# A change to a kernel

A Trainium2 kernel in raw Bass. Each change is traced through the code before it is run; then its result is given, and at the end why.

## The inputs

From the reference program:

~~~python
D_MODEL = 1024
BATCH = 1
SEQ = 512
DEPTH = 1
HEAD_DIM = 64
DIFF_HEADS = 8
DIFF_VDIM = 2 * HEAD_DIM
NSA_HEADS = 16
NSA_GROUPS = 4
NSA_HPG = NSA_HEADS // NSA_GROUPS
CMP_BLOCK = 32
CMP_STRIDE = 16
CMP_HIDDEN = 256
SEL_BLOCK = 64
SEL_TOP = 16
WINDOW = 512
FORCED_SCORE = 1e4
D_FF = 4 * D_MODEL
ROPE_THETA = 10000.0
EPS = 1e-6
Q_BLOCK = 128
DIFF_QK = DIFF_HEADS * 2 * HEAD_DIM
DIFF_V = DIFF_HEADS * DIFF_VDIM
NSA_Q = NSA_HEADS * HEAD_DIM
NSA_KV = NSA_GROUPS * HEAD_DIM
NSA_GATE = NSA_HEADS * 3
MERGE_GATE = 2 * D_MODEL
COLUMN_SPLITS = (DIFF_QK, DIFF_QK, DIFF_V, NSA_Q, NSA_KV, NSA_KV, NSA_KV, NSA_KV, NSA_KV, NSA_KV, NSA_GATE, MERGE_GATE)
D_IN = DIFF_QK * 2 + DIFF_V + NSA_Q + 6 * NSA_KV + NSA_GATE + MERGE_GATE
DEPTH_2 = 2
N_HEADS_A = D_MODEL // HEAD_DIM
WIDTH_A = N_HEADS_A * HEAD_DIM
N_Q_HEADS_B = D_MODEL // HEAD_DIM
N_KV_HEADS_B = 4
GROUP_B = N_Q_HEADS_B // N_KV_HEADS_B
WIDTH_B = N_Q_HEADS_B * HEAD_DIM
WINDOW_2 = 128
def setup_inputs(seed=0):
    out = dict(first_inputs(seed))
    for name, value in second_inputs(seed + 1).items():
        if name != "x":
            out[name + "_2"] = value
    return out
def setup_inputs(seed=0):
    import zlib
    import numpy as np
    out = dict(_drawn_inputs(seed))
    spreads = {}
    factors = {'ln_mix_g': 3.172,
     'diff_q_norm_g': 5.131,
     'diff_k_norm_g': 6.444,
     'diff_lambda_q1': 8.0,
     'diff_lambda_k2': 3.293,
     'diff_subln_g': 5.649,
     'nsa_q_norm_g': 8.0,
     'nsa_k_norm_g': 8.0,
     'cmp_pos_k': 8.0,
     'cmp_pos_v': 3.539,
     'ln_mlp_g': 3.121,
     'norm_a_g_2': 8.0,
     'b_forget_2': 8.0,
     'qnorm_a_g_2': 8.0,
     'knorm_a_g_2': 8.0,
     'kv_norm_g_2': 8.0,
     'knorm_b_g_2': 8.0,
     'norm_b_g_2': 8.0,
     'qnorm_b_g_2': 8.0,
     'sinks_2': 55.136}
    for name, (base, spread) in spreads.items():
        noise = np.random.default_rng([zlib.crc32(name.encode()), seed]).standard_normal(out[name].shape)
        drawn = base * np.exp(spread * noise) if base else spread * noise
        out[name] = __import__('jax').numpy.asarray(drawn.astype(out[name].dtype))
    for name, factor in factors.items():
        out[name] = (out[name] * factor).astype(out[name].dtype)
    return out
~~~

## The kernel

This version passes the check below. Parts that the changes do not touch are left out, as marked.

~~~python
from contextlib import ExitStack
import concourse.bass as bass
import numpy as np
from concourse import mybir
F32 = mybir.dt.float32
F32R = mybir.dt.float32r
BF16 = mybir.dt.bfloat16
I32 = mybir.dt.int32
ALU = mybir.AluOpType
ACT = mybir.ActivationFunctionType
AX = mybir.AxisListType
P = 128
# ... lines 13 to 33 left out
N_FORGET, N_ANGLE = 18, 10
# ... lines 35 to 40 left out
def plan():
    runs = {}
    runs["diff_in"] = (
        [(f"dq{i}", "w_in", DQ + W * i, 0, 2, "tok", "ht", ("norm", W * i, 8, "dq")) for i in range(2)]
        + [(f"dk{i}", "w_in", DK + W * i, 0, 2, "tok", "ht", ("norm", 1024 + W * i, 8, "dk")) for i in range(2)]
        + [(f"dv{i}", "w_in", DV + W * i, 0, 2, "tok", "ht", ("plain", 2048 + W * i)) for i in range(2)]
        + [(f"mg0{i}", "w_in", MG + W * i, 0, 2, "col", "ht", ("act", "Sigmoid", "mx", i)) for i in range(2)])
    runs["nsa_in"] = (
        [(f"pd{i}", "w_proj_diff", W * i, 0, 2, "col", "ys", ("gate_mul", i)) for i in range(2)]
        + [("kc", "w_in", KC, 0, 2, "tok", "ht", ("plain", 1024))]
        + [(f"nq{i}", "w_in", NQ + W * i, 0, 2, "tok", "ht", ("norm", W * i, 8, "nq")) for i in range(2)]
        + [("ks", "w_in", KS, 0, 2, "tok", "ht", ("norm", 1536, 4, "ks")),
           ("kw", "w_in", KW, 0, 2, "tok", "ht", ("norm", 2048, 4, "kw")),
# ... lines 54 to 63 left out
    runs["fox_in"] = (
        [("fq0", "w_in_a_2", FQ, 0, 2, "tok", "ht", ("norm", 0, 8, "fq")),
         ("fg", "w_in_a_2", FG, 0, 0, "narrow", "ht", ("narrow", 16)),
         ("fq1", "w_in_a_2", FQ + W, 0, 2, "tok", "ht", ("norm", W, 8, "fq"))]
        + [(f"fk{i}", "w_in_a_2", FK + W * i, 0, 2, "tok", "ht", ("norm", 1024 + W * i, 8, "fk")) for i in range(2)]
# ... lines 69 to 71 left out
    runs["swa_in"] = (
        [("skv", "w_kv_2", 0, 0, 2, "tok", "ht", ("norm", 1024, 4, "sk"))]
        + [(f"sq{i}", "w_in_b_2", W * i, 0, 2, "tok", "ht", ("norm", W * i, 8, "sq")) for i in range(2)])
# ... lines 75 to 77 left out
    for name, groups in runs.items():
        out[name] = []
        for n, w, c, r, units, kind, src, then in groups:
# ... lines 81 to 83 left out
            rotated = then[0] == "norm" and then[3] not in ("fq", "fk")
# ... lines 85 to 94 left out
            normed += then[0] == "norm"
# ... lines 96 to 98 left out
class Unit:
# ... lines 100 to 105 left out
    def first(self):
        return isinstance(self.n, int) and self.n < 2
class Attention:
    def __init__(self, name, units, stage=0, banded=False, lead=0, run=None):
# ... lines 110 to 112 left out
        self.lead, self.run, self.steps = lead, run, NT * units
# ... lines 114 to 152 left out
FOX = Attention("fox", 8, lead=1, run="fox_side")
SWA = Attention("swa", 8, banded=True, lead=2, run="swa_side")
def program(nc, I, out):
    RUNS = plan()
    LAST = {a: [g for r in RUNS.values() for g in r if g["by"] == a][-1]["freed"] for a in ("act", "dve")}
    with ExitStack() as ctx:
        KB = 1024
        at = {"ht": 0, "raw": 32, "spl": 48, "qkv": 80, "mx": 128, "y": 144, "sc": 160}
        arena = ctx.enter_context(nc.sbuf_tensor("arena", [P, 188 * KB // 4], F32))
        base = nc.sbuf_base - 188 * KB
        def region(name, where, shape, dt=F32, plus=0):
            return nc.alloc_sbuf_tensor_at(name, [P, *shape], dt, offset=base + at[where] * KB + plus)
# ... lines 165 to 237 left out
        CUMD = nc.dram_tensor("decay_sums", [1, 16 * 3 * S], BF16).ap()
# ... lines 239 to 256 left out
        f_link, f_tr, cum_out, fox_ck0, fox_ck1 = [sem(x) for x in (
            "f_link", "f_tr", "cum_out", "fox_ck0", "fox_ck1")]
# ... lines 259 to 290 left out
        NARROW_2 = [g for g in RUNS["fox_in"] if g["kind"] == "narrow"][0]
# ... lines 292 to 295 left out
        FORGET_BANK = 4 * (RUNS["fox_in"][5]["group"] % 2)
        MEAN_BANK = 4 * (RUNS["nsa_in"][0]["group"] % 2)
        SUB_BANK = 4 - MEAN_BANK
        NEXT_GROUP = [RUNS[r][0]["group"] for r in ("diff_in", "mlp", "fox_in", "swa_in")]
        SIDE = {a.name: RUNS[a.run][0] for a in (FOX, SWA)}
# ... lines 301 to 337 left out
        def _(sp):
            def weights(groups, skip=0, only=None):
                units = [(g, u) for g in groups for u in range(g["units"])][skip:][:only]
# ... lines 341 to 368 left out
            def stage_units(a, pieces):
# ... lines 370 to 375 left out
                def v(m):
                    if not m.first():
# ... lines 378 to 423 left out
            narrow_weights(NARROW_2, used=1)
# ... lines 425 to 430 left out
            weights(RUNS["fox_in"], only=4)
            sp.wait_ge(freed["dve"], RUNS["mlp"][-1]["freed"])
            sp.dma_start(XD, X[:].rearrange("p t n -> p (t n)")).then_inc(x_parked, 16)
            weights(RUNS["fox_in"], skip=4)
            sp.wait_ge(f_link, N_FORGET + 5)
# ... lines 436 to 466 left out
        def _(act):
# ... lines 468 to 487 left out
            def split_hi(n, hold=()):
# ... lines 489 to 491 left out
                for w in hold:
# ... lines 493 to 508 left out
            def evict(g):
# ... lines 510 to 516 left out
                        act.activation(R2[:, b], PS[:, b0 + b], ACT.Relu)\
                           .then_inc(u_relu if b < 3 else freed["act"], 1)
                    for b in range(4):
                        act.wait_ge(u_sq, 4 * g["relus"] + b + 1)
                        act.activation(UU[:, HI, k0 + b], R2[:, b], ACT.Copy).then_inc(u_hi, 1)
                    return
                if then[0] == "mix":
                    for k in range(4 * then[1], 4 * then[1] + 4):
                        act.wait_ge(g_add, k + 1)
                        act.activation(HT[:, HI, k], GG[:, k], ACT.Copy).then_inc(g_hi, 1)
                if g["by"] != "act":
                    return
                if then[0] == "narrow":
                    n = then[1]
                    act.wait_ge(nw_used, 1 if n == 48 else 3)
                    act.activation(NCM[0:n], PS[0:n, b0], ACT.Copy).then_inc(nw_cm, 1)
                    if n == 48:
                        narrow_out(g)
                    return
                act.wait_ge(unit_used, g["unit"] + g["units"])
                if then[0] in ("norm", "plain"):
                    for t in range(NT):
                        last = act.activation(QKV[:, t, then[1]:then[1] + W], PS[:, b0 + t], ACT.Copy)
                    last.then_inc(freed["act"], 1)
                elif then[0] == "act":
                    for b in range(4):
                        last = act.activation(ACC[then[2]][:, 4 * then[3] + b], PS[:, b0 + b],
                                              ACT.Sigmoid if then[1] == "Sigmoid" else ACT.Silu)
                    last.then_inc(freed["act"], 1)
            def narrow_out(g):
                n = g["then"][1]
                src = PS[:, 4 * (g["group"] % 2) + 3].rearrange("p (t n) -> p t n", n=P)[:, :, 0:n]
                act.wait_ge(nw_used, 2 if n == 48 else 4)
                act.activation(GT[:] if n == 48 else FL[:, 0], src, ACT.Sigmoid if n == 48 else ACT.Copy)\
                   .then_inc(freed["act"], 1)
            def root(g):
                if g["then"][0] == "norm":
# ... lines 554 to 560 stand in the diff
                if not primed:
                    for n in (start, start + 1):
                        split_hi(n, hold)
                if first:
                    first()
                for k, g in enumerate(groups):
                    if k in at:
                        at[k]()
                    if k:
                        evict(groups[k - 1])
                        root(groups[k - 1])
# ... lines 572 to 577 stand in the diff
                            act.activation(XN[:, t, 0:W], X[:, t, 0:W], ACT.Square, accum_out=XS[:, 0, t:t + 1])
                if norm:
                    norm_x(norm, groups[-1])
                else:
                    evict(groups[-1])
                    root(groups[-1])
            def norm_x(k, g):
                for t in range(NT):
                    if k == 0:
                        act.wait_ge(x_in[t // 2], 16)
                        act.activation(XN[:, t], X[:, t], ACT.Square, accum_out=XS[:, 1, t:t + 1]).then_inc(x_sq, 1)
                        act.wait_ge(x_sq, t + 1)
                    else:
                        act.wait_ge(*((x_res, (NT - 1) * (k - 1) + t + 1) if t < NT - 1 else (freed["dve"], g["freed"])))
                        act.activation(XN[:, t, W:D], X[:, t, W:D], ACT.Square, accum_out=XS[:, 3, t:t + 1])\
                           .then_inc(x_sq, 1)
                        act.wait_ge(x_ms, NT * (k - 1) + t + 1)
                    act.activation(XS[:, 2, t:t + 1], XS[:, 1, t:t + 1], ACT.Sqrt, bias=EPSC[:], scale=1.0 / D)\
                       .then_inc(x_rt, 1)
                if k == 0:
                    act.wait_ge(ln_in, 16 * 5 + 2)
                for kt in range(KT):
                    act.wait_ge(x_tr, KT * k + kt + 1)
                    act.activation(HT[:, HI, kt], PS[:, bank_of(k, kt)], ACT.Copy,
                                   scale=1.0 if k == 3 else LNG[:, k, kt:kt + 1]).then_inc(x_hi, 1)
            def attend(a):
                s = A[a.name]
                def exps(m, t):
                    idx = NT - 1 - t
                    if idx == 0 and not m.first():
                        act.wait_ge(s["pt_tr"], 4 * (m.n - 1))
                    w = a.width(t) + a.sink
                    for h in range(2):
                        act.wait_ge(s["mx"], 8 * m.n + 2 * idx + h + 1)
                        p = PB[:, m.slot, h, a.offset(t):a.offset(t) + w]
                        last = act.activation(p, PS[:, 2 * (idx % 2) + h, 0:w], ACT.Exp, bias=NM[:, m.slot, h, t:t + 1],
                                              accum_out=LS[:, m.slot, h, t:t + 1])
# ... lines 615 to 623 left out
                def high_qk(m, i):
                    act.wait_ge(s["tk" if i else "tq"], m.n + 1)
                    if i == 0 and not m.first():
# ... lines 627 to 728 left out
            def narrow_hi(i, n):
                act.wait_ge(nw_full, 16 * (i + 1))
                act.wait_ge(nw_zero, i + 1)
                for half in range(2):
                    act.activation(narrow_split(HI, half, n), NW[:, 4 * half:4 * half + 4, 0:n], ACT.Copy)\
                       .then_inc(nw_hi, 1)
# ... lines 735 to 749 left out
                for k in range(KT):
                    act.wait_ge(y_t, k + 1)
                    act.activation(YS[:, HI, k], Y[:, k], ACT.Copy).then_inc(y_hi, 1)
            def hidden(i):
                act.wait_ge(c_hid, i + 1)
                if i:
                    act.wait_ge(c_out, 1)
                act.activation(HID[:].rearrange("p m n -> p (m n)"), PS[:, c_bank(7 if i else 5) + 2 * i, 0:248],
                               ACT.Gelu_apprx_tanh).then_inc(c_gelu, 1)
            def key_root():
                act.wait_ge(c_link, 5)
                act.activation(CS[0:124, 2:3], CS[0:124, 1:2], ACT.Sqrt).then_inc(c_root, 1)
            def compressed():
                hidden(1)
                act.wait_ge(c_tr, 3)
                act.wait_ge(consts, 11)
                for h in range(2):
                    r = slice(HD * h, HD * h + HD)
                    last = act.activation(KBD[r, :, h, 0:N_CMP],
                                          PS[r, 7, 0:124].rearrange("p (g n) -> p g n", n=N_CMP), ACT.Copy)
                last.then_inc(c_kb, 1)
                act.wait_ge(c_out, 2)
                for h in range(2):
                    last = act.activation(KDC[0:124, h], PS[0:124, 6, 0:HD], ACT.Copy)
                last.then_inc(c_kb, 1)
            def compressed_branch():
                act.wait_ge(c_vb, 1)
                for k in range(KT):
                    act.wait_ge(q_tr, k + 1)
                    act.activation(QC[:, k], PS[:, k], ACT.Copy).then_inc(q_kept, 1)
                for g in range(GROUPS):
                    act.wait_ge(q_link, STEP["less", g])
                    act.activation(CP[:, g], CP[:, g], ACT.Exp).then_inc(q_e, 1)
                for g in range(GROUPS):
                    act.wait_ge(q_pt, g + 1)
                    act.activation(PC[:, g], PS[:, 4 + g], ACT.Copy).then_inc(q_pc, 1)
                for k in range(KT):
# ... lines 787 to 793 stand in the diff
                act.wait_ge(lam_d, 2)
                act.activation(LAM[:, 2:4], LAM[:, 0:2], ACT.Exp).then_inc(small_act, 1)
            act.wait_ge(consts, 10)
            norm_x(0, None)
            run(RUNS["diff_in"], at={1: lambdas})
            attend(DIFF)
            sub_norm()
            run(RUNS["nsa_in"], primed=True, at={3: lambda: narrow_hi(0, 48), 5: lambda: hidden(0), 7: key_root})
            compressed()
            compressed_branch()
# ... lines 804 to 810 stand in the diff
                act.activation(ANG[:, 2], ANG[:, 0], ACT.Sin)
                act.activation(ANG[:, 3], ANG[:, 1], ACT.Sin).then_inc(small_act, 1)
            run(RUNS["fox_out"], primed=True, follow=True, at={1: sines}, norm=3)
            run(RUNS["swa_in"], primed=True, follow=True)
            attend_beside(SWA)
            run(RUNS["swa_out"], primed=True)
        @block.vector
        def _(dve):
            def side_lo(n, part):
                dve.wait_ge(hi_done, 8 * n + 4 * part + 4)
                if n not in SIDE_UNITS:
                    dve.tensor_tensor(SPL[:, n % 2, LO, 2 * part:2 * part + 2], RAW[:, n % 2, 2 * part:2 * part + 2],
                                      SPL[:, n % 2, HI, 2 * part:2 * part + 2].bitcast(F32), ALU.subtract)\
                       .then_inc(lo_done, 1)
                    return
                raw, hi, dst = wide(RAW[:, n % 2]), wide(SPL[:, n % 2, HI]), wide(SPL[:, n % 2, LO])
                if n in LN_OF_UNIT:
                    for kt in range(4 * part, 4 * part + 4):
                        last = dve.scalar_tensor_tensor(dst[:, kt], raw[:, kt], LNG[:, LN_OF_UNIT[n], kt:kt + 1],
                                                        hi[:, kt].bitcast(F32), ALU.mult, ALU.subtract)
                else:
                    r = slice(4 * part, 4 * part + 4)
                    last = dve.tensor_tensor(dst[:, r], raw[:, r], hi[:, r].bitcast(F32), ALU.subtract)
                last.then_inc(lo_done, 1)
            def eighth_lo(n, k):
                dve.wait_ge(hi_done, 8 * n + k + 1)
                gain = LNG[:, LN_OF_UNIT[n], k:k + 1] if n in LN_OF_UNIT and n in SIDE_UNITS else 1.0
                last = dve.scalar_tensor_tensor(wide(SPL[:, n % 2, LO])[:, k], wide(RAW[:, n % 2])[:, k], gain,
                                                wide(SPL[:, n % 2, HI])[:, k].bitcast(F32), ALU.mult, ALU.subtract)
                if k % 4 == 3:
                    last.then_inc(lo_done, 1)
            def split_lo(n):
                if n in SIDE_UNITS:
                    side_lo(n, 0)
                    side_lo(n, 1)
                    return
                if n in LN_OF_UNIT:
# ... lines 848 to 880 left out
            def norm_one(g):
                if g["then"][0] != "norm":
# ... lines 883 to 904 left out
            def norm_two(g):
                if g["then"][0] != "norm":
# ... lines 907 to 924 left out
            def evict(g):
                then, b0 = g["then"], 4 * (g["group"] % 2)
                if then[0] == "relu2":
                    k0, n = 4 * then[1], 4 * g["relus"]
                    for b in range(4):
                        if b < 3:
                            dve.wait_ge(u_relu, 3 * g["relus"] + b + 1)
                        else:
                            dve.wait_ge(freed["act"], g["freed"])
                        dve.tensor_tensor(R2[:, b], R2[:, b], R2[:, b], ALU.mult).then_inc(u_sq, 1)
                    for b in range(4):
                        dve.wait_ge(u_hi, n + b + 1)
                        dve.tensor_tensor(UU[:, LO, k0 + b], R2[:, b], UU[:, HI, k0 + b].bitcast(F32),
                                          ALU.subtract).then_inc(u_lo, 1)
                if g["by"] != "dve":
                    return
                dve.wait_ge(unit_used, g["unit"] + g["units"])
                if then[0] == "gate_mul":
                    dve.wait_ge(freed["act"], 8)
                    for b in range(4):
                        k = 4 * then[1] + b
                        last = dve.tensor_tensor(MX[:, k], PS[:, b0 + b], MX[:, k], ALU.mult)
                    last.then_inc(freed["dve"], 1)
                elif then[0] == "mix":
                    dve.wait_ge(freed["act"], RUNS["merge"][1]["freed"])
                    for b in range(4):
                        k = 4 * then[1] + b
                        last = dve.tensor_tensor(GG[:, k], PS[:, b0 + b], GG[:, k], ALU.mult)
                    last.then_inc(freed["dve"], 1)
                    for k in range(4 * then[1], 4 * then[1] + 4):
                        dve.wait_ge(g_hi, k + 1)
                        dve.tensor_tensor(HT[:, LO, k], GG[:, k], HT[:, HI, k].bitcast(F32), ALU.subtract)\
                           .then_inc(g_lo, 1)
                elif then[0] == "residual":
                    x = X[:, :, W * then[1]:W * then[1] + W]
                    if g["weight"] == "w_out":
                        dve.wait_ge(x_in[0], 32)
# ... lines 962 to 968 stand in the diff
                if not primed:
                    for n in (start, start + 1):
                        split_lo(n)
                if first:
                    first()
                for k, g in enumerate(groups):
                    if k in at:
                        at[k]()
                    if k:
                        evict(groups[k - 1])
                        norm_one(groups[k - 1])
                    for u in range(g["units"]):
                        if g["unit"] + u + 2 < end:
# ... lines 982 to 987 stand in the diff
                    norm_x(norm, groups[-1])
                else:
                    evict(groups[-1])
                    norm_one(groups[-1])
                    norm_two(groups[-1])
            def norm_x(k, g):
                def add(t):
                    if k and t < NT:
                        dve.wait_ge(*((x_part, (NT - 1) * (k - 1) + t + 1) if t < NT - 1
                                      else (unit_used, g["unit"] + g["units"])))
                        x = X[:, t, W:D]
                        dve.tensor_tensor(x, PS[:, 4 * (g["group"] % 2) + t], x, ALU.add)\
                           .then_inc(x_res if t < NT - 1 else freed["dve"], 1)
                add(0)
                for t in range(NT):
                    n = NT * k + t + 1
                    add(t + 1)
                    if k:
                        dve.wait_ge(x_sq, n)
                        dve.tensor_tensor(XS[:, 1, t:t + 1], XS[:, 0, t:t + 1], XS[:, 3, t:t + 1], ALU.add)\
                           .then_inc(x_ms, 1)
                    dve.wait_ge(x_rt, n)
                    dve.reciprocal(XS[:, 2, t:t + 1], XS[:, 2, t:t + 1]).then_inc(x_rs, 1)
                    dve.wait_ge(x_rs, n)
                    if k:
                        dve.wait_ge(x_res if t < NT - 1 else freed["dve"],
                                    (NT - 1) * (k - 1) + t + 1 if t < NT - 1 else g["freed"])
                    dve.tensor_scalar(XN[:, t], X[:, t], XS[:, 2, t:t + 1], None, ALU.mult).then_inc(x_n, 1)
                if k == 0:
                    dve.wait_ge(ln_in, 16 * 5 + 2)
                for kt in range(KT):
                    dve.wait_ge(x_hi, KT * k + kt + 1)
                    dve.scalar_tensor_tensor(HT[:, LO, kt], PS[:, bank_of(k, kt)], 1.0 if k == 3 else LNG[:, k, kt:kt + 1],
                                             HT[:, HI, kt].bitcast(F32), ALU.mult, ALU.subtract).then_inc(x_lo, 1)
            def attend(a):
                s = A[a.name]
                def maxima(m, t):
# ... lines 1025 to 1171 left out
            def narrow_lo(i, n):
                for half in range(2):
                    dve.wait_ge(nw_hi, 2 * i + half + 1)
                    dve.tensor_tensor(narrow_split(LO, half, n), NW[:, 4 * half:4 * half + 4, 0:n],
                                      narrow_split(HI, half, n).bitcast(F32), ALU.subtract).then_inc(nw_lo, 1)
# ... lines 1177 to 1189 left out
            def forget():
                then, count = chain(f_link)
                z, e, r, u, p = (FL[:, i] for i in (1, 3, 4, 5, 7))
                dve.wait_ge(freed["act"], NARROW_2["freed"])
# ... lines 1194 to 1207 left out
                assert count[0] == N_FORGET - 1
            def decay_sums():
                dve.wait_ge(f_tr, 1)
                dve.tensor_tensor_scan(CUM[0:16], CZ[0:16], PS[0:16, FORGET_BANK], 0.0, ALU.add, ALU.add).then_inc(f_link, 1)
                left, r = CUM[0:16], slice(0, 16)
                for i in range(3):
                    dve.wait_ge(f_link, N_FORGET + 2 * i)
                    dve.tensor_copy(C3[r, i], left).then_inc(f_link, 1)
                    if i < 2:
                        dve.wait_ge(f_link, N_FORGET + 2 * i + 1)
                        dve.tensor_tensor(CREM[r, i], left, C3[r, i], ALU.subtract).then_inc(f_link, 1)
# ... lines 1219 to 1293 left out
                    elif step == "sum":
                        dve.wait_ge(q_e, g + 1)
                        ins = dve.tensor_reduce(total, rows, AX.X, ALU.add)
                    elif step == "floor":
                        ins = dve.tensor_scalar(floor, total, 1e-30, None, ALU.max)
                    elif step == "rcp":
                        ins = dve.reciprocal(rcp, floor)
                    elif step == "gate":
                        ins = dve.tensor_tensor(by_tile, by_tile, gate[:, g, :, :, 0], ALU.mult)
                    else:
                        ins = dve.tensor_tensor(by_tile, by_tile, CM1[:].unsqueeze(2).to_broadcast([P, NT, 4]), ALU.mult)
                    then(ins)
            def parameters():
                dve.wait_ge(loads, 16 * N_LOADS)
                dve.tensor_copy(CMB[:], CMA[:])
                dve.wait_ge(loads, 16 * N_LOADS)
                for name in QUERY_SETS:
                    k = SETS.index(name)
                    last = dve.tensor_scalar(GAIN[:, k], GAIN[:, k], HD ** -0.5, None, ALU.mult)
                last.then_inc(lam_d, 1)
                dve.tensor_scalar(SUBG[:], SUBG[:], 1.0 - LAMBDA_INIT, None, ALU.mult)
                for i in range(2):
                    last = dve.tensor_tensor_reduce(LAMV[:, 2 * i], LAMV[:, 2 * i], LAMV[:, 2 * i + 1], 1.0, 0.0,
                                                    ALU.mult, ALU.add, LAM[:, i:i + 1])
                last.then_inc(lam_d, 1)
                dve.wait_ge(small_act, 1)
                dve.scalar_tensor_tensor(LAM[:, 0:1], LAM[:, 3:4], -LAMBDA_INIT, LAM[:, 2:3], ALU.add, ALU.subtract)\
                   .then_inc(lam_d, 1)
            dve.wait_ge(ln_in, 16 * 5 + 1)
            dve.tensor_copy(LNG[:].rearrange("p a k -> p (a k)"), PS[:, bank_of(0, KT - 1), 0:5 * KT]).then_inc(ln_in, 1)
            norm_x(0, None)
            run(RUNS["diff_in"], at={1: parameters})
            attend(DIFF)
            sub_norm()
            run(RUNS["nsa_in"], primed=True, at={3: lambda: narrow_lo(0, 48), 4: lambda: inputs(0), 6: lambda: inputs(1), 7: key_norm})
            compressed_branch()
            dve.wait_ge(q_y, KT)
# ... lines 1331 to 1337 stand in the diff
            run(RUNS["swa_in"], primed=True, follow=True)
            attend_beside(SWA)
            run(RUNS["swa_out"], primed=True)
        @block.gpsimd
        def _(pool):
            pool.memset(IDF[:], 0.0).then_inc(consts, 1)
            pool.memset(IDB[:], 0.0).then_inc(consts, 1)
            pool.memset(CAUSAL[:], 0.0).then_inc(consts, 1)
            pool.memset(ID64[:], 0.0)
            pool.memset(BAND64[:], 0.0).then_inc(consts, 1)
            pool.memset(CAUSAL64[:], 0.0).then_inc(consts, 1)
            pool.wait_ge(consts, 5)
            for m in (IDF, IDB):
                pool.affine_select(out=m[:], in_=m[:], compare_op=ALU.not_equal, fill=1.0, base=0,
                                   pattern=[[-1, P]], channel_multiplier=1).then_inc(consts, 1)
            pool.affine_select(out=CAUSAL[:], in_=CAUSAL[:], compare_op=ALU.is_ge, fill=MASKED, base=0,
                               pattern=[[-1, P]], channel_multiplier=1).then_inc(consts, 1)
            pool.memset(ONES[:], 1.0 / P).then_inc(consts, 1)
            pool.memset(EPSC[:], EPS).then_inc(consts, 1)
            pool.memset(KBD[:], 0.0).then_inc(consts, 1)
            pool.memset(ONEB[:], 1.0).then_inc(consts, 1)
            for h in range(2):
                r = slice(HD * h, HD * h + HD)
                pool.wait_ge(consts, 12 + h)
                pool.affine_select(out=ID64[r], in_=ID64[r], compare_op=ALU.not_equal, fill=1.0, base=0,
                                   pattern=[[HD, 2], [-1, P]], channel_multiplier=1)
                pool.affine_select(out=CAUSAL64[r], in_=CAUSAL64[r], compare_op=ALU.is_ge, fill=MASKED, base=0,
                                   pattern=[[HD, 2], [-1, P]], channel_multiplier=1)
                last = pool.affine_select(out=BAND64[r], in_=BAND64[r], compare_op=ALU.is_ge, fill=MASKED, base=-1,
                                          pattern=[[-HD, 2], [1, P]], channel_multiplier=-1)
                last.then_inc(consts, 1)
            pool.wait_ge(consts, 14)
            small = []
            for i, nm in enumerate(("diff_q_norm_g", "diff_k_norm_g", "nsa_q_norm_g")):
                small.append((GAIN[:, i], I[nm][0:1, :].partition_broadcast(P)))
            for b in range(2):
                small.append((GAIN[:, 3 + b], I["nsa_k_norm_g"][0, 1 + b:2 + b, :].partition_broadcast(P)))
# ... lines 1375 to 1397 left out
            def norm_parts(g):
# ... lines 1399 to 1402 left out
                if g["then"][0] != "norm":
# ... lines 1404 to 1423 left out
            def run(groups):
                for g in groups:
                    norm_parts(g)
# ... lines 1427 to 1476 left out
            run(RUNS["diff_in"])
# ... lines 1478 to 1481 left out
            run(RUNS["nsa_in"])
# ... lines 1483 to 1485 left out
            run(RUNS["merge"])
            clear_narrow(RUNS["mlp"][-1])
            run(RUNS["fox_in"])
            attend_beside(FOX)
            run(RUNS["swa_in"])
            attend_beside(SWA)
        @block.tensor
        def _(pe):
# ... lines 1494 to 1511 left out
                    if k % 2 == 0:
                        pe.wait_ge(lo_done, 2 * n + k // 2 + 1)
                    if g["name"] in needs:
                        ready, base = needs[g["name"]]
                        kt = UK * u + k
                        pe.wait_ge(ready, base + (max(kt + 1, 4) if ready is x_lo else kt + 1))
                    for b in range(4):
                        last = product(g, u, k, b)
                last.then_inc(unit_used, 1)
            def bank_free(g):
                for r in RUNS.values():
                    for o in r:
                        if o["group"] == g["group"] - 2 and o["kind"] != "side":
                            pe.wait_ge(freed[o["by"]], o["freed"])
                for a in (FOX, SWA):
                    s, side = A[a.name], SIDE[a.name]["group"]
                    if g["group"] == side + 1:
                        pe.wait_ge(*need(a, "e", a.steps))
                    if g["group"] == side + 2:
                        pe.wait_ge(*need(a, "pt_a", a.steps))
                        pe.wait_ge(*need(a, "pt_b", a.steps))
                        pe.wait_ge(*need(a, "o", a.units))
                        pe.wait_ge(*need(a, "kept", SIDE_TILES))
            def narrow(g, i):
                n, b = g["then"][1], 4 * (g["group"] % 2)
                pe.wait_ge(nw_lo, 2 * i + 2)
                for kt in range(KT):
                    for j, (x, y) in enumerate(((HI, HI), (HI, LO), (LO, HI))):
                        k = P * (kt % 4)
                        last = pe.matmul(PS[:, b], NWS[:, 2 * y + kt // 4, 2560 + k:2560 + k + P], HT[:, x, kt],
                                         start=(kt == 0 and j == 0), stop=(kt == KT - 1 and j == 2))
                last.then_inc(nw_used, 1)
            def narrow_across(g, i):
                n, b = g["then"][1], 4 * (g["group"] % 2)
                pe.wait_ge(nw_cm, i + 1)
                for t in range(NT):
                    last = pe.transpose(PS[:, b + 3, P * t:P * t + n], NCM[0:n, P * t:P * t + P], IDF[0:n, 0:n])
                last.then_inc(nw_used, 1)
# ... lines 1550 to 1556 stand in the diff
                    bank_free(g)
                    if g["kind"] == "narrow":
                        narrow(g, 0 if g["then"][1] == 48 else 1)
                    for u in range(g["units"]):
                        if norm and g is groups[-1] and u == g["units"] - 1:
# ... lines 1562 to 1567 stand in the diff
                s = A[a.name]
                pe.wait_ge(s["e"], 4 * a.units)
                pe.wait_ge(s["mx"], 8 * a.units)
                pe.wait_ge(s["pt_a"], (2 if a.is_diff else 4) * a.units)
                pe.wait_ge(s["pt_b"], (2 if a.is_diff else 4) * a.units)
                pe.wait_ge(s["o"], a.units // 2 if a.is_nsa else a.units)
            def sub_norm():
                for k in range(KT):
                    pe.wait_ge(y_sq, k + 1)
                    for t in range(NT):
                        n = NT * k + t
                        last = pe.matmul(PS[:, MEAN_BANK, n:n + 1], TS[:, k % 2, P * t:P * t + P], ONES[:, 0:1],
                                         start=True, stop=True)
                    last.then_inc(y_mean, 1)
                pe.wait_ge(y_ri, 1)
                pe.transpose(PS[0:NT * KT, MEAN_BANK + 1, 0:P], SS[:], IDF[:]).then_inc(y_mean, 1)
                pe.wait_ge(y_ri, 2)
                for k in range(KT):
                    if k >= 4:
                        pe.wait_ge(y_t, k - 3)
                    for t in range(NT):
                        n = NT * k + t
                        last = pe.matmul(PS[:, SUB_BANK + k % 4, P * t:P * t + P],
                                         IDF[0:NT * KT, n:n + 1].to_broadcast([NT * KT, P]), RR8[0:NT * KT],
                                         start=True, stop=True)
                    last.then_inc(y_mean, 1)
            def tokens_across(i):
                kc = RUNS["nsa_in"][2]
                pe.wait_ge(freed["act"], kc["freed"])
                if i:
                    pe.wait_ge(freed["act"], RUNS["nsa_in"][4]["freed"])
                for g in range(GROUPS):
                    b = c_bank(6 if i else 4) + g
                    src = QKV[:, :, 1024 + 256 * i + HD * g:1024 + 256 * i + HD * g + HD]
                    for t in range(NT):
                        n = P - (t == NT - 1)
                        pe.transpose(PS[0:HD, b, P * t + 1:P * t + 1 + n], src[0:n, t], IDF[0:n, 0:n])
# ... lines 1605 to 1789 left out
            def attend_beside(a):
# ... lines 1791 to 1876 left out
                def side(k, first, end):
                    n, cols = g["unit"] + k // 2, slice(P * (k % 2), P * (k % 2) + P)
                    for kt in range(first, end):
# ... lines 1880 to 1893 left out
                last_in = RUNS["fox_in" if a.is_fox else "swa_in"]
# ... lines 1895 to 1904 left out
                    turn(m, i)
                pe.wait_ge(consts, 14)
                scores_of(0)
                for n in range(a.steps + 2):
                    m, i = divmod(n, NT)
                    if n + 1 < a.steps:
                        scores_of(n + 1)
                    if n >= 2:
                        values_of(n - 2)
                    if 1 <= n <= a.steps:
                        turn_p(n - 1)
                    part(m, i)
            norm_x(0, None)
            run(RUNS["diff_in"])
            pe.wait_ge(freed["act"], 8)
            attend(DIFF)
            banks_left(DIFF)
            sub_norm()
            def keys_out_values_in():
                pe.wait_ge(freed["act"], RUNS["nsa_in"][5]["freed"])
                second_layer(0)
                first_layer(1)
            pe.wait_ge(loads, 16 * N_LOADS)
            run(RUNS["nsa_in"], at={4: lambda: tokens_across(0), 5: lambda: first_layer(0),
                                    6: lambda: tokens_across(1), 7: keys_out_values_in})
            narrow_across(RUNS["nsa_in"][-1], 0)
            pe.wait_ge(freed["act"], RUNS["nsa_in"][-1]["freed"])
            pe.wait_ge(n_done, 8)
            compressed()
            compressed_branch()
            attend(NSA)
            banks_left(NSA)
            run(RUNS["merge"], norm=1)
            run(RUNS["mlp"], norm=2)
            def forget_across():
                pe.wait_ge(freed["act"], RUNS["fox_in"][3]["freed"])
                pe.wait_ge(f_link, N_FORGET - 1)
# ... lines 1942 to 1949 stand in the diff
            attend_beside(SWA)
            run(RUNS["swa_out"])
def constants():
    half = HD // 2
    inv = np.float32(10000.0) ** (-np.arange(half, dtype=np.float32) / np.float32(half))
    ang = np.arange(S, dtype=np.float32)[:, None] * inv[None, :]
    by_tile = lambda x: np.ascontiguousarray(x.reshape(NT, P, half).transpose(1, 0, 2))
    centre = np.arange(N_CMP, dtype=np.float32) * CMP_STRIDE + np.float32((CMP_BLOCK - 1) / 2.0)
    cang = np.tile(centre[:, None] * inv[None, :], (GROUPS, 1))
    sel = np.zeros((GROUPS * N_CMP, GROUPS, 4, 32), np.float32)
    for g in range(GROUPS):
        for n in range(N_CMP):
            sel[g * N_CMP + n, g, :, n] = 1.0
    block = (np.arange(P)[:, None] // 32 % 2 == np.arange(P)[None, :] // HD).astype(np.float32)
    end = np.arange(32) * CMP_STRIDE + CMP_BLOCK - 1
    token = np.arange(NT)[None, :] * P + np.arange(P)[:, None]
    seen = (end[None, None, :] <= token[:, :, None]) & (np.arange(32) < N_CMP)
    inv2 = (np.float32(500000.0) ** (-np.arange(0, ROT2, 2, dtype=np.float32) / np.float32(ROT2)))[None, :]
    return {"inv_freq_2": inv2.astype(np.float32), "cos_table": by_tile(np.cos(ang)), "sin_table": by_tile(np.sin(ang)),
            "cmp_cos": np.cos(cang), "cmp_sin": np.sin(cang), "cmp_sel": sel.reshape(GROUPS * N_CMP, GROUPS, P),
            "cmp_block": block, "cmp_mask": np.where(seen, 0.0, MASKED).astype(np.float32),
            "cmp_seen": np.ascontiguousarray(seen.any(-1).astype(np.float32))}
def kernel(**inputs):
    import concourse.bacc as bacc
    from concourse.bass_utils import run_bass_kernel_spmd
    nc = bacc.Bacc("TRN2", target_bir_lowering=False, num_devices=1)
    arrays = {name: np.ascontiguousarray(a) for name, a in {**inputs, **constants()}.items()}
    I = {name: nc.dram_tensor(name, a.shape, mybir.dt.from_np(a.dtype), kind="ExternalInput").ap()
         for name, a in arrays.items()}
    out = nc.dram_tensor("out", (1, S, D), F32, kind="ExternalOutput").ap()
    program(nc, I, out)
    return run_bass_kernel_spmd(nc, [arrays], core_ids=[0]).results[0]["out"]
~~~

## The check

Each version is built for the chip and then run in the instruction-level simulator with its race detector on. The run must end, and the outputs must be finite and agree with the reference within bounds. A version can fail by a data race, a semaphore race, a deadlock, NaN or inf, wrong values, a read of memory that it has not written, or a refusal by the build. The simulator fills memory that was never written with NaN and refuses most reads of bytes that still belong to an earlier tile.

## Change 1, to the kernel above

~~~diff
--- before.py
+++ after.py
@@ -554,7 +554,7 @@
                     n, heads = g["normed"], g["then"][2]
                     act.wait_ge(n_ms, n + 1)
                     act.activation(RT[:, 0:NT * heads], SS[:, 0:NT * heads], ACT.Sqrt).then_inc(n_rt, 1)
-            def run(groups, hold=(), primed=False, follow=False, first=None, at={}, norm=0):
+            def run(groups, hold=(), primed=False, follow=False, first=None, at={}, between={}, norm=0):
                 units = [(g, u) for g in groups for u in range(g["units"])]
                 start = units[0][0]["unit"]
                 end = start + len(units) + (2 if follow else 0)
@@ -572,6 +572,8 @@
                     for u in range(g["units"]):
                         if g["unit"] + u + 2 < end:
                             split_hi(g["unit"] + u + 2)
+                        if u == 0 and k in between:
+                            between[k]()
                     if norm and k == len(groups) - 1:
                         act.wait_ge(freed["dve"], groups[k - 1]["freed"])
                         for t in range(NT):
@@ -787,7 +789,6 @@
                     act.wait_ge(q_o, k + 1)
                     act.activation(Y[:, k], PS[:, k % 4], ACT.Copy).then_inc(q_y, 1)
             def forget():
-                narrow_out(NARROW_2)
                 act.wait_ge(f_link, 2)
                 act.activation(FL[:, 3], FL[:, 2], ACT.Exp, scale=-1.0).then_inc(small_act, 1)
             def lambdas():
@@ -804,7 +805,8 @@
             attend(NSA)
             run(RUNS["merge"], hold=[(A["nsa"]["pt_tr"], 4 * NSA.units)], follow=True, first=split_y, norm=1)
             run(RUNS["mlp"], primed=True, follow=True, norm=2)
-            run(RUNS["fox_in"], primed=True, follow=True, at={0: lambda: narrow_hi(1, 16), 3: forget})
+            run(RUNS["fox_in"], primed=True, follow=True, at={0: lambda: narrow_hi(1, 16), 3: forget},
+                between={2: lambda: narrow_out(NARROW_2)})
             attend_beside(FOX)
             def sines():
                 act.wait_ge(p_link, N_ANGLE)
@@ -962,7 +964,7 @@
                     if g["weight"] == "w_out_a_2":
                         dve.wait_ge(x_back, 16)
                     dve.tensor_tensor(x, PS[:, b0:b0 + 4], x, ALU.add).then_inc(freed["dve"], 1)
-            def run(groups, primed=False, follow=False, first=None, at={}, norm=0):
+            def run(groups, primed=False, follow=False, first=None, at={}, between={}, norm=0):
                 units = [(g, u) for g in groups for u in range(g["units"])]
                 start = units[0][0]["unit"]
                 end = start + len(units) + (2 if follow else 0)
@@ -982,6 +984,8 @@
                             split_lo(g["unit"] + u + 2)
                         if k and u == 0:
                             norm_two(groups[k - 1])
+                        if u == 0 and k in between:
+                            between[k]()
                     if k and not g["units"]:
                         norm_two(groups[k - 1])
                 if norm:
@@ -1331,7 +1335,8 @@
             attend(NSA)
             run(RUNS["merge"], follow=True, first=split_y, norm=1)
             run(RUNS["mlp"], primed=True, follow=True, norm=2)
-            run(RUNS["fox_in"], primed=True, follow=True, at={0: lambda: narrow_lo(1, 16), 3: forget, 5: decay_sums})
+            run(RUNS["fox_in"], primed=True, follow=True, at={0: lambda: narrow_lo(1, 16), 3: forget},
+                between={4: decay_sums})
             dve.wait_ge(cum_out, 16)
             attend_beside(FOX)
             run(RUNS["fox_out"], primed=True, follow=True, at={1: angles}, norm=3)
@@ -1550,7 +1555,7 @@
             needs = {"dq0": (x_lo, 0), "pd0": (y_lo, 0), "pn0": (y_lo, KT), "wo0": (g_lo, 0), "up00": (x_lo, KT),
                      "dn00": (u_lo, 0), "dn10": (u_lo, 2 * KT), "fq0": (x_lo, 2 * KT), "foa0": (y_lo, 2 * KT),
                      "skv": (x_lo, 3 * KT), "sob0": (y_lo, 3 * KT)}
-            def run(groups, norm=0, at={}):
+            def run(groups, norm=0, at={}, between={}):
                 for n, g in enumerate(groups):
                     if n in at:
                         at[n]()
@@ -1562,6 +1567,8 @@
                             last_unit(g, u, g["unit"] + u)
                         else:
                             unit(g, u, g["unit"] + u)
+                        if u == 0 and n in between:
+                            between[n]()
                 if norm:
                     norm_x(norm, groups[-2])
             def banks_left(a):
@@ -1942,8 +1949,8 @@
                 for t in range(NT):
                     last = pe.transpose(PS[0:16, FORGET_BANK, P * t:P * t + P], FL[:, 7, t], IDF[:])
                 last.then_inc(f_tr, 1)
-                pe.wait_ge(f_link, N_FORGET)
-            run(RUNS["fox_in"], at={3: lambda: narrow_across(NARROW_2, 1), 5: forget_across})
+            run(RUNS["fox_in"], at={5: lambda: pe.wait_ge(f_link, N_FORGET)},
+                between={2: lambda: narrow_across(NARROW_2, 1), 4: forget_across})
             attend_beside(FOX)
             run(RUNS["fox_out"], norm=3)
             run(RUNS["swa_in"])
~~~

### Trace

**Step 1. The hunks in order.**
- ACT `run` gains the parameter `between={}`.
- ACT `run` calls `between[k]()` after the first unit's `split_hi`.
- ACT `forget` loses `narrow_out(NARROW_2)`, which waits on `nw_used`, reads PSUM, writes `FL[:, 0]` and increments `freed["act"]`.
- ACT `fox_in` call: `between={2: narrow_out}`.
- DVE `run` gains `between`, called after `split_lo` and `norm_two` of the first unit.
- DVE `fox_in` call: `decay_sums` (`f_tr`, `f_link`, `CUM`, `C3`, `CREM`, bank `FORGET_BANK`) moves from before group 5 to inside group 4.
- PE `run` gains `between`, called after the first unit's matmuls.
- PE: `forget_across` loses its last line, the wait `f_link >= N_FORGET`, which becomes `at[5]`. `narrow_across(…, 1)` moves from `at[3]` to inside group 2, and `forget_across` from `at[5]` to inside group 4.

**Step 2. Indices and banks.** The printed part of `fox_in` is 0 `fq0`, 1 `fg` (no units), 2 `fq1`, 3 `fk0`, 4 `fk1`; index 5 is left out. `fq1` and `fk1` have two units, so `u == 0` exists and each callback runs exactly once. Let `fq0` use the set of four banks called S; consecutive group numbers alternate by `4 * (g["group"] % 2)`. Then `fg`, `fk0` and group 5 use the other set T, while `fq1` and `fk1` use S. `FORGET_BANK` is the first bank of T. `narrow` writes T+0, and `narrow_across` writes T+3.

Number the fox units from 0: `fq0` has 0,1; `fq1` 2,3; `fk0` 4,5; `fk1` 6,7.

**Step 3. Does `narrow_across` inside `fq1` disturb the open accumulation?** Unit 2 leaves partial sums in set S. The transposes write T+3. The Trainium skill's PSUM page confines the clearing of `has_written` to the bank written, so the bits of S survive for unit 3. T+3 itself is free: `fq0` waited through `needs` on `x_lo` up to the last chunk, so the norm's reads of PSUM are over, and `bank_free(fg)` ran earlier in the PE's order. The banks are disjoint and the accumulation is intact.

**Step 4. Can PE and ACT wait on each other in group 2?** PE after unit 2: `pe.wait_ge(nw_cm, 2)`. ACT at k=2 first runs `evict(groups[1])`, that is `fg`: `act.wait_ge(nw_used, 3)`, met by `narrow` in group 1, then `NCM` is written and `nw_cm` becomes 2. That stands before any `split_hi` of k=2, so PE gets its value.

ACT then does `split_hi(4)`, which reuses slot 0 after unit 2; PE raises `unit_used` for unit 2 before `narrow_across`. ACT then calls `narrow_out`: `act.wait_ge(nw_used, 4)`, met by the transposes. PE's next unit, 3, was split while unit 1 was handled (1+2), so it does not need ACT past `narrow_out`. No cycle here.

**Step 5. Does the count of `freed["act"]` keep its order?** The old order was `fq0` evicted at k=1, `narrow_out` in `at[3]`, then `evict(fq1)` at k=3, because `at[k]` precedes `evict`. The new order is `fq0` at k=1, `narrow_out` inside k=2, `evict(fq1)` at k=3. The sequence of increments is unchanged, so `NARROW_2["freed"]` still names the same one. DVE `forget` waits on it before the logits, and `bank_free(fk0)` waits on it before set T is overwritten. The read of T+3 is therefore closed on both sides.

**Step 6. ACT `forget` without `narrow_out`.** At `at[3]` ACT waits `f_link >= 2`. DVE `forget` at its own `at[3]` needs `freed["act"] >= NARROW_2["freed"]`, now reached one group earlier on ACT's queue. ACT then does the `Exp` and raises `small_act`. The middle of DVE's chain (1194 to 1207) is left out; the printed assertion gives `f_link` = 17 at its end, if `N_FORGET` is 18. It stands where it stood.

**Step 7. `forget_across` inside `fk1`.** After unit 6 PE waits `freed["act"] >= RUNS["fox_in"][3]["freed"]`. That is `evict(fk0)` on ACT at the head of k=4, needing `unit_used` through unit 5, already done. Before it, ACT at k=3 does `forget`, `evict(fq1)`, `root(fq1)`, `split_hi(6)` and `split_hi(7)`; the latter two need units 4 and 5 consumed, which they are. PE next waits `f_link >= 17`, from DVE's `at[3]`, with nothing of unit 7 or later in its printed needs. The transposes go to `FORGET_BANK` in T, emptied by that very eviction, while unit 6's sums sit in S. PE raises `f_tr` to 1.

**Step 8. `decay_sums` on DVE in k=4.** Before it DVE runs `norm_one(fk0)`, `split_lo(8)` and `norm_two(fk0)`. `split_lo(8)` needs `hi_done` for unit 8; ACT does `split_hi(8)` after `evict(fk0)` and `root(fk0)`, and needs unit 6 consumed. PE raised `unit_used` for unit 6 before it began waiting in `forget_across`. `root(fk0)` waits for `n_ms`, whose producer stands in `norm_one(fk0)`, ahead on DVE, which in turn waits for hidden Pool code that the change does not touch. So DVE arrives, and `f_tr` arrives. PE's unit 7 was split at k=3, so PE can finish group 4 whatever DVE does in the callback.

**Step 9. Who protects `FORGET_BANK` from group 5 until the scan has read it?** The removed wait returns as `at={5: lambda: pe.wait_ge(f_link, N_FORGET)}`, and the call sits before `bank_free(g)`. The scan raises 17 to 18 at completion, so group 5's first matmul into T follows it. During the scan PE writes only S (unit 7), and ACT's possible `evict(fk1)` reads S: different banks, so no collision under the PSUM page's bank rule.

**Step 10. `f_link` values.** Scan 18; i=0 waits 18, copy 19, wait 19, subtract 20; i=1 waits 20, then 21, 22; i=2 waits 22, copy 23. SP's `N_FORGET + 5` is 23. All of these increments come from DVE, so no wait can be met by a different source. SP's wait still follows its `fox_in` weight loads, and DVE's `cum_out` wait still follows the run.

**Step 11. Earlier writes to `FL`, `CUM`, `C3`, `CREM`.** Their addresses are left out. `narrow_out` now loses only the wait inside `split_hi(5)`; `decay_sums` loses only `split_lo(9)`. Neither wait guards a printed use of those names. `CZ` has its writer in left-out lines; DVE reaches the scan with all earlier waits but `split_lo(9)`'s behind it. No operand changes engine or memory, so legality stays as it was.

**Step 12. Weighing.** No fault was found. The riskiest new access is the forget transposes into `FORGET_BANK` with group 4 half done. It is closed before by `pe.wait_ge(freed["act"], RUNS["fox_in"][3]["freed"])` and after by the `at[5]` wait on `f_link`. The residue is unseen overlap of the small buffers. The forecast is a pass.

Verdict before the run: it passes the check (chance of passing: 91 in 100).

### Result

The version passed the check. It also gave the right result on a Trainium2 chip.

## Why change 1 passed

A near version deadlocked:

~~~text
DeadlockException: Deadlock detected!
simulate(): machine quiescent with 45 timeline(s) still parked — deadlock:
  core 0 I-12319: parked on SemWait { wait: SyncWait { sync_type: semaphore, id: 103, ant_name: Some("lo_done"), wait_mode: sem_ge_imm, wait_value: Some(159), wait_reg: None }, receive_overhead_ns: 29 }
  core 0 I-1233
~~~

From that version to this one:

~~~diff
--- before.py
+++ after.py
@@ -790,5 +790,4 @@
                     act.activation(Y[:, k], PS[:, k % 4], ACT.Copy).then_inc(q_y, 1)
             def forget():
-                narrow_out(NARROW_2)
                 act.wait_ge(f_link, 2)
                 act.activation(FL[:, 3], FL[:, 2], ACT.Exp, scale=-1.0).then_inc(small_act, 1)
@@ -807,5 +806,6 @@
             run(RUNS["merge"], hold=[(A["nsa"]["pt_tr"], 4 * NSA.units)], follow=True, first=split_y, norm=1)
             run(RUNS["mlp"], primed=True, follow=True, norm=2)
-            run(RUNS["fox_in"], primed=True, follow=True, at={0: lambda: narrow_hi(1, 16)}, between={2: forget})
+            run(RUNS["fox_in"], primed=True, follow=True, at={0: lambda: narrow_hi(1, 16), 3: forget},
+                between={2: lambda: narrow_out(NARROW_2)})
             attend_beside(FOX)
             def sines():
~~~

The place most easily broken is ACT's wait for DVE's chain: `act.wait_ge(f_link, 2)` in `forget`. The code decides it: a callback in `between[2]` runs after the first unit's `split_hi` but before the second's, whereas `at[3]` runs after both.

DVE starts its own `forget` at `at[3]`, so only after `split_lo` of fox units 4 and 5 (counted from 0). `split_lo` of unit 5 waits on `hi_done`, which ACT raises in `split_hi(5)`.

The near version used `between={2: forget}`. ACT would stop at `f_link` before `split_hi(5)`, DVE would stop at `hi_done` for unit 5 before raising `f_link`, and PE would starve on `lo_done`. The message shows a wait for `lo_done` 159. By `2 * n + k // 2 + 1`, that is the first half of unit 79, likely fox unit 5; the absolute start is left out.

Here, on ACT, only `between={2: lambda: narrow_out(NARROW_2)}` moves early. Its waits are `nw_used` and nothing from DVE's later queue, and PE raises `nw_used` to 4 between its units 2 and 3. The `f_link` wait stays at `3: forget`, when both splits of group 2 are issued. The version passed in the simulator and on a chip.

The trace in hindsight. Step 4 decided it: `narrow_out` needs only `nw_used` from PE, whose next unit was already split. Step 6 kept the `f_link` wait at `at[3]`, but did not spell out that DVE reaches its `at[3]` only through `split_hi(5)`, the edge the near version closed into a cycle. Steps 7 to 11 recount correctly: 17, 18 and 23 for `f_link`, units 8 and 9 split in group 4. Steps 2, 6, 8 and 11 leaned on left-out lines: group numbering, the middle of DVE's chain, the Pool part of the norm and buffer addresses. The pass settles, for these inputs, the small-buffer overlap left as residue; the chip gave the right result as well.

To carry over. When a block moves from between groups into the gap between one group's units, check each of its waits: the engine that must answer may first need the second unit's split, which now stands behind the block on the waiting engine's own queue.
